# A change to a kernel

A Trainium2 kernel in raw Bass. Each change is traced through the code before it is run; then its result is given, and at the end why.

## The inputs

From the reference program:

~~~python
D_MODEL = 1024
BATCH = 1
SEQ = 512
DEPTH = 1
D_MIX = D_MODEL
D_HG = D_MIX // 2
HG_HEAD_DIM = 128
HG_HEADS = D_HG // HG_HEAD_DIM
D_RG = D_MIX - D_HG
RG_BLOCKS = 8
RG_BLOCK_DIM = D_RG // RG_BLOCKS
RG_CONV_W = 4
RG_CONV_LEFT = RG_CONV_W // 2
RG_C = 8.0
D_FF = 2816
CHUNK = 64
EPS = 1e-6
N_MOD = 9
IN_COLS = 5 * D_HG + 2 * D_RG
kernel_name = "hymba_hgrn2_rglru_macaron_adaln"
~~~

The reference program's inputs, by name, type and shape:

~~~text
x: float32 [1, 512, 1024]
c: float32 [1, 1024]
w_ada: float32 [1, 1024, 9216]
b_ada: float32 [1, 9216]
ffn1_norm: float32 [1, 1024]
ffn1_w1: float32 [1, 1024, 2816]
ffn1_w3: float32 [1, 1024, 2816]
ffn1_w2: float32 [1, 2816, 1024]
mix_norm: float32 [1, 1024]
w_in: float32 [1, 1024, 3584]
hg_lb_fwd: float32 [2, 512]
hg_lb_bwd: float32 [2, 512]
hg_out_norm: float32 [1, 128]
rg_conv_w: float32 [1, 4, 512]
rg_conv_b: float32 [1, 512]
rg_wa_fwd: float32 [1, 8, 64, 64]
rg_ba_fwd: float32 [1, 512]
rg_wx_fwd: float32 [1, 8, 64, 64]
rg_bx_fwd: float32 [1, 512]
rg_lam_fwd: float32 [1, 512]
rg_wa_bwd: float32 [1, 8, 64, 64]
rg_ba_bwd: float32 [1, 512]
rg_wx_bwd: float32 [1, 8, 64, 64]
rg_bx_bwd: float32 [1, 512]
rg_lam_bwd: float32 [1, 512]
w_out: float32 [1, 1024, 1024]
ffn2_norm: float32 [1, 1024]
ffn2_w1: float32 [1, 1024, 2816]
ffn2_w3: float32 [1, 1024, 2816]
ffn2_w2: float32 [1, 2816, 1024]
final_norm: float32 [1024]
~~~

## The kernel

This version passes the check below. Parts that the changes do not touch are left out, as marked.

~~~python
from contextlib import ExitStack
import numpy as np
import concourse.bass as bass
from concourse import mybir
F32 = mybir.dt.float32
F32R = mybir.dt.float32r
U8 = mybir.dt.uint8
ALU = mybir.AluOpType
ACT = mybir.ActivationFunctionType
P = 128
T = 512
D = 1024
FF = 2816
KD = D // P
KF = FF // P
TC = T // P
HEADS = 4
RT = 4
N_MOD = 9
EPS = 1e-6
UNIT = KD * P
# ... lines 22 to 34 left out
EVACS = [sum(w != "v" for w, _ in Z_UNITS[:m + 1]) for m in range(len(Z_UNITS))]
TANH_MIN = -1.0 + 2.0 ** -24
OUT_BLOCKS = ([(k, o) for k in range(6) for o in range(4)] + [(k, o) for k in range(5) for o in (4, 5)]
              + [(k, o) for k in (6, 7) for o in range(4)] + [(k, o) for k in (5, 6, 7) for o in (4, 5)]
# ... lines 39 to 45 stand in the diff
_at = 0
for _name, _n in (("c", 8), ("b_ada", 72), ("norm0", 8), ("norm1", 8), ("norm2", 8), ("norm3", 8),
                  ("lb", 16), ("hg_norm", 1), ("conv_w", 16), ("conv_b", 4), ("ba", 8), ("bx", 8), ("lam", 8)):
# ... lines 49 to 51 left out
def build(nc, xt, wu, wada, vecs_in, bd_in, consts_in, out):
    with ExitStack() as ctx:
        place = [nc.sbuf_base + (-nc.sbuf_base) % 64]
        def at(name, shape, dt, offset):
            n = int(np.prod(shape[1:])) * (1 if dt == U8 else 4)
            return nc.alloc_sbuf_tensor_at(name, shape, dt, offset=offset), offset + (n + 63) // 64 * 64
        def sb(name, shape, dt=F32):
            t, place[0] = at(name, shape, dt, place[0])
            return t
        def sem(name):
            return ctx.enter_context(nc.semaphore(name))
        x = sb("x", [P, KD, T])
        h_at = place[0]
        hhi = sb("hhi", [P, KD, T], F32R)
        hlo = sb("hlo", [P, KD, T], F32R)
        raw = sb("raw", [P, 2, UNIT])
        whi = sb("whi", [P, 2, UNIT], F32R)
        wlo = sb("wlo", [P, 2, UNIT], F32R)
        vecs = sb("vecs", [P, N_VEC])
        ident = sb("ident", [P, P])
# ... lines 72 to 83 stand in the diff
        lbm, omh = small[:, 16:24], small[:, 24:32]
        nomh, omk = small[:, 120:128], small[:, 128:136]
        half_b, half_gain = small[:, 56:72], small[:, 72:73]
        arena = place[0]
        off = arena
        early, off = at("early", [P, BLOCKS, KD, T], F32, off)
        raw2, off = at("raw2", [P, 2, UNIT], F32, off)
        whi2, off = at("whi2", [P, 2, UNIT], F32R, off)
        wlo2, off = at("wlo2", [P, 2, UNIT], F32R, off)
        off = arena
        ghi, off = at("ghi", [P, KF, T], F32R, off)
        glo, off = at("glo", [P, KF, T], F32R, off)
        sq, off = at("sq", [P, 4, T], F32, off)
        silu_sb, off = at("silu_sb", [P, T], F32, off)
# ... lines 98 to 103 stand in the diff
        yhi, _ = at("yhi", [P, KD, T], F32R, h_at)
        ylo, _ = at("ylo", [P, KD, T], F32R, h_at + KD * T * 4)
        off = arena
        vn, off = at("vn", [P, TC, T], F32, off)
        pt, off = at("pt", [P, TC * TC, P], F32, off)
        w3, off = at("w3", [P, 2, 3, T], F32, off)
        cum, off = at("cum", [P, 2, 2, T], F32, off)
        dif, off = at("dif", [P, 2, 2, T], F32, off)
        dec, off = at("dec", [P, 2, 2, T], F32, off)
        qk, off = at("qk", [P, 2, 2, T], F32, off)
        lg, off = at("lg", [P, 2 * 517], F32, off)
        far, off = at("far", [P, 4, P], F32, off)
        tot, off = at("tot", [P, 2, TC], F32, off)
        etot, off = at("etot", [P, 2, 2, TC], F32, off)
        lgend, off = at("lgend", [P, TC], F32, off)
        masks, off = at("masks", [P, 7, P], U8, off)
        resets, off = at("resets", [P, T], F32, off)
        osb, osq = tmp[:, 0, :], tmp[:, 1, :]
        sg, off = at("sg", [P, HEADS, T], F32, off)
        xc, off = at("xc", [P, RT, T], F32, off)
        rxp, off = at("rxp", [P, RT, T + 4], F32, off)
        hr, _ = at("hr", [P, RT, T], F32, off - RT * (T + 4) * 4)
        gg, _ = at("gg", [P, RT, T], F32, off)
        ra, off = at("ra", [P, RT, T], F32, off)
        on, _ = at("on", [P, HEADS, T], F32, off)
        rt, off = at("rt", [P, RT, T], F32, off)
        ri, off = at("ri", [P, RT, T], F32, off)
        mask_f = dif[:].rearrange("p a l t -> p (a l t)")[:, 0:7 * P]
        a2 = tmp
        bd, off = at("bd", [P, 4, RT, P], F32, off)
# ... lines 134 to 142 stand in the diff
            return bank[(6, 6, 0, 6, 7)[n]][:, 0:TC]
        def rb(n):
            return bank[(7, 7, 1, 7, 7)[n]]
# ... lines 146 to 154 stand in the diff
        hi_done, lo_done, unit_used = sem("hi_done"), sem("lo_done"), sem("unit_used")
        ones_set, cs_done, small_done = sem("ones_set"), sem("cs_done"), sem("small_done")
        ada_added, mod_summed, mod_ready = sem("ada_added"), sem("mod_summed"), sem("mod_ready")
# ... lines 158 to 164 stand in the diff
        x_ready, out_ready, stored = sem("x_ready"), sem("out_ready"), sem("stored")
        masks_set = sem("masks_set")
        v_copied, z_evac, rxp_zero = sem("v_copied"), sem("z_evac"), sem("rxp_zero")
        conv_step, xc_ready = sem("conv_step"), sem("xc_ready")
        gates_summed, gate_evac, tanh_done, a_done = sem("gates_summed"), sem("gate_evac"), sem("tanh_done"), sem("a_done")
        a2_done, one_a2, root_done = sem("a2_done"), sem("one_a2"), sem("root_done")
        rg_step, rg_scanned = sem("rg_step"), sem("rg_scanned")
        clamped, k_done, ln_done = sem("clamped"), sem("k_done"), sem("ln_done")
        cum_step, cum_ready, tot_ready, etot_done = sem("cum_step"), sem("cum_ready"), sem("tot_ready"), sem("etot_done")
# ... lines 174 to 180 stand in the diff
            return vecs[:, VEC[name] + i:VEC[name] + i + n]
        def mod(name, i=0, n=1):
            m = MODS.index(name) * KD + i
            return mods[:, m:m + n]
        SHIFT = ("sh1", "sh2", "sh3")
        STEPS = 4 + len(LEVELS)
        STEPS_AT = ([[0], [1, 2]] + [[g + 1] for g in range(2, 10)],
                    [[0, 1], [2], [3, 4], [5, 6], [7], [8, 9], [10]])
        QG_COUNT = {z: 1 + sum(w in "qg" for w, _ in Z_UNITS[:m]) for m, z in enumerate(Z_UNITS) if z[0] in "qg"}
# ... lines 190 to 201 left out
        def _(sp_):
            sp_.dma_start(vecs[:], vecs_in).then_inc(vecs_loaded, 16)
            sp_.dma_start(ident[:], consts_in[:, 0:P]).then_inc(vecs_loaded, 16)
# ... lines 205 to 208 left out
            for q in range(BLOCKS):
                for i in range(4):
                    n = 4 * q + i
                    sp_.dma_start(early[:, q, 2 * i:2 * i + 2, :].rearrange("p k c -> p (k c)"), wada[n]
                                  ).then_inc(first_loaded[n], 16)
# ... lines 214 to 217 left out
            with sp_.Fori(2, N_UNITS // 2) as j:
                for s in range(2):
                    sp_.wait_ge(lo_done, 2 * j + (s - 1))
# ... lines 221 to 227 left out
        def _(pool):
            def add_squares(n, part):
                if part == 0:
                    pool.wait_ge(sq_done, KD * n + 4)
                    nc.gpsimd.tensor_tensor(sq[:, 0:2, :], sq[:, 0:2, :], sq[:, 2:4, :], ALU.add).then_inc(sq_added, 1)
                    pool.wait_ge(sq_added, 4 * n + 1)
                    nc.gpsimd.tensor_tensor(sq[:, 0, :], sq[:, 0, :], sq[:, 1, :], ALU.add).then_inc(sq_added, 1)
                else:
                    pool.wait_ge(sq_done, KD * n + 6)
                    nc.gpsimd.tensor_tensor(sq[:, 0, :], sq[:, 0, :], sq[:, 1, :], ALU.add).then_inc(sq_added, 1)
# ... lines 238 to 258 stand in the diff
                if k >= 4:
                    pool.wait_ge(ada_added, k - 3)
                pool.dma_start(ada[:, k % 4, :], wada[16 + k]).then_inc(ada_loaded[k % 4], 16)
            with pool.Fori(3, N_MOD) as j:
# ... lines 263 to 269 left out
            pool.wait_ge(sq_used, 3 * 2)
# ... lines 271 to 282 left out
            for h in range(HEADS):
# ... lines 284 to 291 left out
                for i, hw in enumerate(LEVELS):
# ... lines 293 to 299 left out
                    nc.gpsimd.tensor_tensor(d5[:, :, :, 0, :], ref, c5[:, :, :, 0, :],
                                            ALU.subtract).then_inc(dif_done, 1)
# ... lines 302 to 310 left out
        def _(act):
            def hi(j, slot):
                act.wait_ge(raw_loaded[slot], 16 if isinstance(j, int) and j == 0 else 16 * j)
                if not (isinstance(j, int) and j == 0):
                    act.wait_ge(unit_used, 2 * j + (slot - 1))
                nc.scalar.activation(whi[:, slot, :], raw[:, slot, :], ACT.Copy).then_inc(hi_done, 1)
            def hi_u(u):
                if u < N_UNITS:
                    hi(u // 2, u % 2)
            def square(n, d):
                act.wait_ge(x_ready, KD * (n - 1) + d + 1)
                act.wait_ge(sq_used, 3 * n + (d >= 4))
                nc.scalar.activation(sq[:, d % 4, :], x[:, d, :], ACT.Square).then_inc(sq_done, 1)
            def root(n):
                act.wait_ge(sq_used, 3 * (n + 1))
                nc.scalar.activation(rms[:], sums(n), ACT.Sqrt, bias=epst[:], scale=1.0 / D).then_inc(rms_done, 1)
            def first_square(d):
                act.wait_ge(x_loaded[d // 2], 16)
                nc.scalar.activation(sq0[:, d, :], x[:, d, :], ACT.Square).then_inc(sq_done, 1)
            def hi_extra(slot):
# ... lines 331 to 350 stand in the diff
                    nc.scalar.activation(hhi[:, d, :], tmp[:, d % 2, :], ACT.Identity,
                                         bias=mod(SHIFT[n], d)).then_inc(hhi_done, 1)
            def hi_second(slot):
                act.wait_ge(raw_loaded[slot], 32)
                act.wait_ge(unit_used, slot + 1)
                nc.scalar.activation(whi[:, slot, :], raw[:, slot, :], ACT.Copy).then_inc(hi_done, 1)
            def up_step(n, f, fp, i):
                j = (U_FFN1, U_FFN2)[n] // 2 + 2 * i + fp
                is_early = isinstance(f, int) and KF * n + f < 2
                if not is_early:
                    hi(j + 1, 0)
# ... lines 362 to 366 left out
                nc.scalar.activation(silu_sb[:], bank[fp], ACT.Silu).then_inc(silu_done, 1)
# ... lines 368 to 372 left out
                nc.scalar.activation(ghi[:, bass.ds(f, 1), :].rearrange("p a t -> p (a t)"), g32[:],
                                     ACT.Copy).then_inc(ghi_done, 1)
# ... lines 375 to 381 left out
            def ffn_down(n):
                norm = (1, 3)[n]
                u0 = (U_FFN1, U_FFN2)[n] + 2 * KF
                if n == 0:
                    act.wait_ge(small_done, 1)
                    nc.scalar.activation(small[:, 32:40], small[:, 32:40], ACT.Exp).then_inc(cs_done, 1)
                    nc.scalar.activation(small[:, 40:56], small[:, 40:56], ACT.Exp).then_inc(cs_done, 1)
                nc.scalar.preload_act_table(ACT.Sqrt)
                for half in range(2):
                    u = u0 + HALF_UNITS * half
                    hi_u(u + 2)
                    if half:
                        for d in range(4):
                            square(norm, d)
                    with act.Fori(0, (PAIR_UNITS if half else HALF_UNITS - 1) // 2) as i:
                        for s in range(2):
                            v = u + 3 + s
                            hi(i + v // 2, v % 2)
                for d in range(4, KD):
                    if d < 7:
                        hi_u(u + PAIR_UNITS + d - 2)
                    square(norm, d)
# ... lines 404 to 424 stand in the diff
            h_upper(1)
            zi = {u: m for m, u in enumerate(Z_UNITS)}
            def z_bank(m):
                act.wait_ge(unit_used, U_MIX + m + 1)
                return bank[m % 2]
            def z_post(m):
                what, i = Z_UNITS[m]
                hi_u(U_MIX + m + 2)
                if what == "v":
                    if i == 3:
                        act.wait_ge(unit_used, U_MIX + m + 1)
                        for c in range(TC):
                            nc.scalar.activation(vn[:, c, :], bank[2 + c], ACT.Copy, scale=0.5).then_inc(v_copied, 1)
                    return
                src = z_bank(m)
                if what == "rx":
                    nc.scalar.activation(rxp[:, i, 2:2 + T], src, ACT.Copy).then_inc(z_evac, 1)
                elif what == "g":
                    nc.scalar.activation(sg[:, i, :], src, ACT.Tanh, scale=0.5).then_inc(z_evac, 1)
                elif what == "gate":
                    act.wait_ge(rg_scanned, RT + i + 1)
                    nc.scalar.activation(gg[:, i, :], src, ACT.Copy).then_inc(z_evac, 1)
                else:
# ... lines 448 to 450 left out
                    slot = {"f": 0, "q": 1, "b": 2}[what]
                    nc.scalar.activation(w3[:, i % 2, slot, :], src, ACT.Tanh, scale=0.5).then_inc(z_evac, 1)
            def logs(h):
                if h:
                    act.wait_ge(cum_ready, 2 * h)
                for lane in range(2):
                    c = 4 * lane + h
                    act.wait_ge(clamped, 2 * h + lane + 1)
                    nc.scalar.activation(lg[:, 517 * lane:517 * lane + T], w3[:, h % 2, 2 * lane, :], ACT.Ln,
                                         bias=lbm[:, c:c + 1], scale=omh[:, c:c + 1]).then_inc(ln_done, 1)
                for lane in range(2):
# ... lines 462 to 464 left out
                    nc.scalar.activation(k, k, ACT.Identity, bias=omk[:, c:c + 1],
                                         scale=nomh[:, c:c + 1]).then_inc(k_done, 1)
            def gate_post(dr, ct):
# ... lines 468 to 471 left out
                nc.scalar.activation(ra[:, ct, :], bank[gate_bank(dr, ct)], ACT.Tanh, bias=half_b[:, gi:gi + 1],
                                     scale=0.5).then_inc(gate_evac, 1)
                nc.scalar.activation(ri[:, ct, :], bank[gate_bank(dr, ct) + 1], ACT.Tanh, bias=half_b[:, 8 + gi:9 + gi],
                                     scale=0.5).then_inc(gate_evac, 1)
                act.wait_ge(gate_evac, 2 * gi + 1)
                nc.scalar.activation(rt[:, ct, :], ra[:, ct, :], ACT.Tanh, bias=sp4[:, gi:gi + 1],
                                     scale=sp4[:, gi:gi + 1]).then_inc(tanh_done, 1)
            def rg_exp(dr, ct):
                gi = RT * dr + ct
                act.wait_ge(tanh_done, gi + 1)
                nc.scalar.activation(ra[:, ct, :], ra[:, ct, :], ACT.Exp, bias=nsp4[:, gi:gi + 1],
                                     scale=nsp4[:, gi:gi + 1]).then_inc(a_done, 1)
# ... lines 484 to 501 left out
            def block_copy(h, s):
# ... lines 503 to 510 left out
                else:
                    p4 = pt[:].rearrange("p (a b) t -> p a b t", a=TC)
                    dst = {1: p4[:, 0:2, 2:4, :], 2: p4[:, 2:4, 0:2, :], 3: pt[:, 0:16:5, :]}[s]
# ... lines 514 to 525 left out
            def o_root(h):
                act.wait_ge(osum_done, h + 1)
                nc.scalar.activation(rms[:], sums(4), ACT.Sqrt, bias=epst[:],
                                     scale=1.0 / P).then_inc(orms_done, 1)
# ... lines 530 to 619 left out
        def _(dve):
            def lo(j, slot):
                dve.wait_ge(hi_done, 2 * j + (slot + 1))
                nc.vector.tensor_tensor(wlo[:, slot, :], raw[:, slot, :], whi[:, slot, :],
                                        ALU.subtract).then_inc(lo_done, 1)
# ... lines 625 to 627 left out
            def ada_add(j, k):
# ... lines 629 to 631 left out
                dst = acc
                if k == 7:
                    dst = fin
# ... lines 635 to 639 left out
                else:
                    nc.vector.scalar_tensor_tensor(dst[:], ada[:, k % 4, :], cs[:, k:k + 1], acc[:], ALU.mult,
                                                   ALU.add).then_inc(ada_added, 1)
            def mod_bias(j):
                dve.wait_ge(mod_summed, j - 1)
                nc.vector.tensor_tensor(mods[:, bass.ds(8 * j, 8)], modp, vecs[:, bass.ds(8 * j + VEC["b_ada"], 8)],
                                        ALU.add).then_inc(mod_ready, 1)
            def add_first_squares(i):
                dve.wait_ge(sq_done, 4 * i + 4)
                a = 4 * i
                nc.vector.tensor_tensor(sq0[:, a:a + 2, :], sq0[:, a:a + 2, :], sq0[:, a + 2:a + 4, :], ALU.add
# ... lines 651 to 673 stand in the diff
                                        of_block(vecs[:, VEC["b_ada"]:VEC["b_ada"] + 2 * KD], q), ALU.add
                                        ).then_inc(block_ready, 1)
                dve.wait_ge(block_ready, 2 * q + 1)
                d = 2 * q
                nc.vector.scalar_tensor_tensor(scale[:, d:d + 2], mod("sc1", d, 2), 1.0, vec("norm0", d, 2), ALU.add,
                                               ALU.mult).then_inc(block_ready, 1)
            def first_tmp(d):
# ... lines 681 to 705 stand in the diff
                for d in range(KD + 1):
                    if d < KD:
                        if d >= 2:
                            dve.wait_ge(hlo_done, KD * n + d - 1)
                        nc.vector.scalar_tensor_tensor(tmp[:, d % 2, :], x[:, d, :], scale[:, KD * n + d:KD * n + d + 1],
                                                       rb(n), ALU.mult, ALU.mult).then_inc(htmp_done, 1)
                    if d:
                        dve.wait_ge(hhi_done, KD * n + d)
                        nc.vector.scalar_tensor_tensor(hlo[:, d - 1, :], tmp[:, (d - 1) % 2, :], mod(SHIFT[n], d - 1),
                                                       hhi[:, d - 1, :], ALU.add, ALU.subtract).then_inc(hlo_done, 1)
            def up_step(n, f, fp, i, mod_j=None):
# ... lines 717 to 727 left out
                nc.vector.tensor_tensor(g32[:], silu_sb[:], bank[2 + fp], ALU.mult).then_inc(gate_prod, 1)
# ... lines 729 to 731 left out
                nc.vector.tensor_tensor(glo[:, bass.ds(f, 1), :].rearrange("p a t -> p (a t)"), g32[:],
                                        ghi[:, bass.ds(f, 1), :].rearrange("p a t -> p (a t)"),
                                        ALU.subtract).then_inc(glo_done, 1)
                for k in ks[2:4]:
                    ada_add(mod_j, k)
            def update(n, d, src):
# ... lines 738 to 742 left out
                nc.vector.scalar_tensor_tensor(x[:, d, :], src, gates[:, KD * n + d:KD * n + d + 1], x[:, d, :],
                                               ALU.mult, ALU.add).then_inc(x_ready, 1)
            def columns(n):
# ... lines 746 to 749 left out
                if sc:
                    nc.vector.scalar_tensor_tensor(scale[:, KD * (n + 1):KD * (n + 2)], mod(sc, 0, KD), 1.0,
                                                   vec(f"norm{n + 1}", 0, KD), ALU.add, ALU.mult).then_inc(cols_ready, 1)
            def ffn_down(n):
# ... lines 754 to 756 left out
                for half in range(2):
                    u = u0 + HALF_UNITS * half
                    lo_u(u + 2)
                    if n == 0 and half == 0:
                        small_values()
                    if half:
                        for d in range(4):
                            update(branch, d, bank[4 + d])
                    with dve.Fori(0, (PAIR_UNITS if half else HALF_UNITS - 1) // 2) as i:
                        for s in range(2):
                            v = u + 3 + s
                            lo(i + v // 2, v % 2)
                for d in range(4, KD):
# ... lines 770 to 779 stand in the diff
                chain[0] += 1
                ins.then_inc(cum_step, 1)
                dve.wait_ge(cum_step, chain[0])
            lam, y_, ym, s_, s2, q_ = (small[:, 8 * i:8 * i + 8] for i in (10, 4, 11, 12, 13, 14))
            lb_e, t8, t9 = small[:, 40:56], small[:, 120:128], small[:, 128:136]
            step(nc.vector.tensor_scalar(lam, vec("lam", 0, 8), -1.0, None, ALU.mult))
            step(nc.vector.tensor_tensor(y_, lam, vec("lam", 0, 8), ALU.min))
            lb0, lb1 = vec("lb", 0, 8), vec("lb", 8, 8)
            step(nc.vector.tensor_tensor(t8, lb0, lb1, ALU.max))
# ... lines 789 to 795 stand in the diff
                step(nc.vector.tensor_tensor(s2, s_, s_, ALU.mult))
                step(nc.vector.tensor_scalar(q_, s2, 1.0 / 17, None, ALU.mult))
                for o in (15, 13, 11, 9, 7, 5, 3):
                    step(nc.vector.scalar_tensor_tensor(q_, q_, 1.0 / o, s2, ALU.add, ALU.mult))
                step(nc.vector.scalar_tensor_tensor(q_, q_, 1.0, s_, ALU.add, ALU.mult))
                step(nc.vector.tensor_scalar(lam, lam, 0.0, None, ALU.max))
                step(nc.vector.scalar_tensor_tensor(q_, q_, 2.0, lam, ALU.mult, ALU.add))
                step(nc.vector.tensor_scalar(nsp4, q_, -4.0, None, ALU.mult))
                step(nc.vector.tensor_scalar(sp4, q_, 4.0, None, ALU.mult))
                step(nc.vector.tensor_scalar(half_b, vec("ba", 0, 16), 0.5, None, ALU.mult))
                step(nc.vector.tensor_scalar(half_gain, vec("hg_norm"), 0.5, None, ALU.mult))
                step(nc.vector.tensor_tensor(t8, lb_e[:, 0:8], lb_e[:, 8:16], ALU.add))
# ... lines 808 to 810 left out
                step(nc.vector.tensor_tensor(t9, lb_e[:, 0:8], lb_e[:, 8:16], ALU.add))
                step(nc.vector.tensor_tensor(t9, t9, lb_e[:, 0:8], ALU.subtract))
                step(nc.vector.tensor_scalar(omh, t9, -0.5, 0.5, ALU.mult, ALU.add))
                step(nc.vector.tensor_tensor(lbm, t9, omh, ALU.add))
# ... lines 815 to 838 stand in the diff
                up_step(0, 2 + fp, fp, 1, 2)
            with dve.Fori(2, 8) as i:
                for fp in range(2):
# ... lines 842 to 890 left out
            def z_post(m):
                what, i = Z_UNITS[m]
                lo_u(U_MIX + m + 2)
                if what in "qg":
                    dst = w3[:, i % 2, 1, :] if what == "q" else sg[:, i, :]
# ... lines 896 to 1004 left out
            for r in range(HEADS):
# ... lines 1006 to 1012 left out
                for g, steps in enumerate(gaps):
# ... lines 1014 to 1019 left out
                        z_post(first + g // 2 - 1)
                    if r == 3 and g in (3, 5):
                        lo_u(U_OUT + g // 2 + 1)
# ... lines 1023 to 1029 stand in the diff
                        one_minus_a2(1, g - 5)
                    if r == 1 and g in (5, 8):
                        recur(1, g // 8)
                    if r == 2 and g in (2, 4):
# ... lines 1034 to 1042 left out
                if r < 3:
                    far_scores(r + 1)
                    z_post(first + 4)
                else:
# ... lines 1047 to 1053 stand in the diff
            columns(1)
            dve.wait_ge(cols_ready, 4)
            for d in range(KD):
# ... lines 1057 to 1063 stand in the diff
                up_step(1, fp, fp, 0)
            with dve.Fori(1, KF // 2) as i:
                for fp in range(2):
                    up_step(1, 2 * i + fp, fp, i)
            ffn_down(1)
            dve.wait_ge(rb_done, 4)
            for d in range(KD):
                nc.vector.scalar_tensor_tensor(outt[:, d, :], x[:, d, :], vec("norm3", d), rb(3), ALU.mult,
                                               ALU.mult).then_inc(out_ready, 1)
        @block.tensor
        def _(pe):
            def three(dst, slot, col, rhi, rlo, start, stop, up=whi, low=wlo):
# ... lines 1076 to 1079 left out
            def up_step(n, f, fp, i):
                j = (U_FFN1, U_FFN2)[n] // 2 + 2 * i + fp
                if isinstance(f, int) and f == 0:
                    for t in range(KD + 2):
                        for s, k in ((0, t), (1, t - 2)):
                            if not 0 <= k < KD:
                                continue
                            if k == 0:
                                pe.wait_ge(lo_done, 2 * j + 1 + s)
                            if s == 0:
                                pe.wait_ge(hlo_done, KD * (0, 2)[n] + k + 1)
# ... lines 1091 to 1119 left out
            def ffn_down(n):
# ... lines 1121 to 1147 left out
                for d in range(4):
                    v = u0 + HALF_UNITS + PAIR_UNITS + d
                    pe.wait_ge(lo_done, v + 1)
# ... lines 1151 to 1154 left out
            def norm_sums(n, part):
                if part == 0 and n:
                    pe.wait_ge(x_ready, KD * (n - 1) + 4)
                if part < 2:
                    pe.wait_ge(sq_added, 4 * n + 2 + 2 * part)
                else:
                    pe.wait_ge(sq_done, KD * n + 8)
                slot = (0, 0, 3)[part]
                for c in range(TC):
                    ins = nc.tensor.matmul(sums(n)[:, c:c + 1], sq[:, slot, c * P:(c + 1) * P], ones[:, 0:1],
                                           start=(part == 0 and c == 0), stop=(part == 2), skip_group_check=True)
                ins.then_inc(sq_used, 1)
            def keep_busy(b, n):
                for _ in range(n):
                    nc.tensor.matmul(bank[b][:, 0:P], ident[:], ones[:], start=True, stop=True)
            def norm_turn(n, b):
                norm_sums(n, 1)
                keep_busy(b, 3)
                norm_sums(n, 2)
                keep_busy(b, 5)
# ... lines 1175 to 1203 stand in the diff
                for c in range(TC):
                    ins = nc.tensor.matmul(sums(0)[:, c:c + 1], sq0[:, 4 * i, c * P:(c + 1) * P], ones[:, 0:1],
                                           start=(i == 0 and c == 0), stop=(i == 1), skip_group_check=True)
                ins.then_inc(sq_used, 1 + i)
            def first_unit(u, ks):
                pe.wait_ge(lo_done, u + 1)
                up, low = ((whi, wlo), (whi2, wlo2))[u // 2]
                for k in ks:
                    pe.wait_ge(hlo_done, k + 1)
                    ins = three(bank[2 * (u % 2) + u // 2], u % 2, k * P, hhi[:, k, :], hlo[:, k, :], k == 0, k == KD - 1,
# ... lines 1214 to 1248 stand in the diff
            for fp in range(2):
                up_step(0, 2 + fp, fp, 1)
            up_step(0, 4, 0, 2)
# ... lines 1252 to 1263 left out
            def z_half(m, part):
                u = U_MIX + m
                what, i = Z_UNITS[m]
                if part == 0:
                    pe.wait_ge(lo_done, u + 1)
                if what == "v":
                    k = 2 * i + part
                    if i == 0:
                        pe.wait_ge(hlo_done, KD + k + 1)
                    elif part == 0:
                        pe.wait_ge(hlo_done, KD + 2 * i + 2)
                    a, b = (w[:, u % 2, part * T:(part + 1) * T] for w in (whi, wlo))
                    for c in range(TC):
                        dst, cc = bank[2 + c], slice(c * P, (c + 1) * P)
# ... lines 1278 to 1306 left out
            def scores(h, s):
# ... lines 1308 to 1312 left out
                dst = bank[4 + (STEPS * h + s) % 2]
# ... lines 1314 to 1332 left out
            def pv(h):
# ... lines 1334 to 1340 left out
                for c in range(TC):
                    ins = nc.tensor.matmul(bank[6], vn[:, c, h * P:(h + 1) * P],
                                           pt[:, 4 * c:4 * c + 4, :].rearrange("p b t -> p (b t)"), start=(c == 0),
                                           stop=(c == TC - 1))
                ins.then_inc(pv_done, 1)
            def o_sums(h):
                pe.wait_ge(osq_done, h + 1)
                if h:
                    pe.wait_ge(on_done, h)
                for c in range(TC):
                    ins = nc.tensor.matmul(sums(4)[:, c:c + 1], osq[:, c * P:(c + 1) * P], ones[:, 0:1], start=True,
# ... lines 1352 to 1360 stand in the diff
                    u = U_OUT + n // 8
                    if n % 8 == 0:
                        pe.wait_ge(lo_done, u + 1)
# ... lines 1364 to 1472 left out
~~~

## The check

Each version is built for the chip and then run in the instruction-level simulator with its race detector on. The run must end, and the outputs must be finite and agree with the reference within bounds. A version can fail by a data race, a semaphore race, a deadlock, NaN or inf, wrong values, a read of memory that it has not written, or a refusal by the build. The simulator fills memory that was never written with NaN and refuses most reads of bytes that still belong to an earlier tile.

## Change 1, to the kernel above

~~~diff
--- before.py
+++ after.py
@@ -39,7 +39,7 @@
               + [(k, o) for o in (6, 7) for k in range(KD)])
 Z_COLUMN = {"q": 0, "f": 512, "b": 1024, "v": 1536, "g": 2048, "rx": 2560, "gate": 3072}
 BLOCKS = 4
-ON_PE = (4, 2, 2, 0)
+COLUMNS = 32
 MODS = ("sc1", "sh1", "g1", "sh2", "sc2", "g2", "sh3", "sc3", "g3")
 MOD_AT = {"sh1": 0, "sc1": 1, "g1": 2, "sh2": 3, "sc2": 4, "g2": 5, "sh3": 6, "sc3": 7, "g3": 8}
 VEC = {}
@@ -72,12 +72,12 @@
         ones = sb("ones", [P, P])
         epst = sb("epst", [P, 1])
         cs = sb("cs", [P, KD])
+        cs32 = sb("cs32", [P, KD, COLUMNS])
         mods = sb("mods", [P, N_MOD * KD])
         scale = sb("scale", [P, 3 * KD])
         gates = sb("gates", [P, 3 * KD])
         rms = sb("rms", [P, TC])
         rinv = sb("rinv", [P, TC])
-        diag = sb("diag", [P, TC, P])
         tmp = sb("tmp", [P, 2, T])
         small = sb("small", [P, 136])
         sp4, nsp4 = small[:, 0:8], small[:, 8:16]
@@ -98,6 +98,7 @@
         g32, off = at("g32", [P, T], F32, off)
         sq0, _ = at("sq0", [P, KD, T], F32, off)
         ada, off = at("ada", [P, 4, D], F32, off)
+        rows, _ = at("rows", [P, 2, T], F32, off)
         acc, off = at("acc", [P, D], F32, off)
         fin, off = at("fin", [P, D], F32, off)
         outt, _ = at("outt", [P, KD, T], F32, arena)
@@ -134,9 +135,8 @@
         psum = ctx.enter_context(nc.psum_tensor("psum", [P, 8, T], F32))
         bank = [psum[:, b, :] for b in range(8)]
         modp = psum[:, 5, 0:8]
-        xr, rbs = sq, g32
         def modq(q):
-            return bank[(5, 4)[q % 2]][:, 0:4]
+            return bank[6][:, 4 + 4 * q:8 + 4 * q]
         def of_block(t, q):
             return t[:, 0:2 * KD].rearrange("p (m d) -> p m d", m=2)[:, :, 2 * q:2 * q + 2]
         def sums(n):
@@ -146,9 +146,8 @@
         vecs_loaded, mix_loaded = sem("vecs_loaded"), sem("mix_loaded")
         x_loaded = [sem(f"x_loaded{i}") for i in range(4)]
         first_loaded = [sem(f"first_loaded{i}") for i in range(4 * BLOCKS)]
-        first_added, block_summed, block_ready, xr_done = (sem("first_added"), sem("block_summed"), sem("block_ready"),
-                                                           sem("xr_done"))
-        rb_copied = sem("rb_copied")
+        rows_done, rows_copied, rows_added = sem("rows_done"), sem("rows_copied"), sem("rows_added")
+        block_summed, block_ready, cs32_zero = sem("block_summed"), sem("block_ready"), sem("cs32_zero")
         extra_loaded = [sem(f"extra_loaded{i}") for i in range(2)]
         ada_loaded = [sem(f"ada_loaded{i}") for i in range(4)]
         raw_loaded = [sem(f"raw_loaded{i}") for i in range(2)]
@@ -158,7 +157,7 @@
         cols_ready = sem("cols_ready")
         sq_done, sq_added, sq_used = sem("sq_done"), sem("sq_added"), sem("sq_used")
         rms_done, rinv_done = sem("rms_done"), sem("rinv_done")
-        diag_done, rb_done, htmp_done = sem("diag_done"), sem("rb_done"), sem("htmp_done")
+        rb_done, htmp_done = sem("rb_done"), sem("htmp_done")
         hhi_done, hlo_done = sem("hhi_done"), sem("hlo_done")
         zq_done, gelu_done = sem("zq_done"), sem("gelu_done")
         silu_done, gate_prod, ghi_done, glo_done = sem("silu_done"), sem("gate_prod"), sem("ghi_done"), sem("glo_done")
@@ -174,7 +173,7 @@
         dif_done, dec_done, qk_done, far_done = sem("dif_done"), sem("dec_done"), sem("qk_done"), sem("far_done")
         scored, blk_copied, blk_masked = sem("scored"), sem("blk_copied"), sem("blk_masked")
         pv_done, osb_done, osq_done, osum_done = sem("pv_done"), sem("osb_done"), sem("osq_done"), sem("osum_done")
-        orms_done, orinv_done, odiag_done, orb_done = sem("orms_done"), sem("orinv_done"), sem("odiag_done"), sem("orb_done")
+        orms_done, orinv_done, orb_done = sem("orms_done"), sem("orinv_done"), sem("orb_done")
         on_step, on_done, yrg_done, yhi_done, y_ready = (sem("on_step"), sem("on_done"), sem("yrg_done"),
                                                          sem("yhi_done"), sem("y_ready"))
         def vec(name, i=0, n=1):
@@ -238,21 +237,6 @@
                     pool.wait_ge(sq_done, KD * n + 7)
                     pool.wait_ge(sq_added, 4 * n + 3)
                     nc.gpsimd.tensor_tensor(sq[:, 0, :], sq[:, 0, :], sq[:, 2, :], ALU.add).then_inc(sq_added, 1)
-            def lower(u, raw, up, low):
-                pool.wait_ge(hi_done, u + 1)
-                nc.gpsimd.tensor_tensor(low[:, u % 2, :], raw[:, u % 2, :], up[:, u % 2, :], ALU.subtract
-                                        ).then_inc(lo_done, 1)
-            def x_rooted(d):
-                nc.gpsimd.tensor_tensor(xr[:, d - 4, :], x[:, d, :], rbs[:], ALU.mult).then_inc(xr_done, 1)
-            for u in range(2):
-                lower(u, raw, whi, wlo)
-            pool.wait_ge(rb_copied, 1)
-            x_rooted(4)
-            x_rooted(5)
-            for u in range(2, 4):
-                lower(u, raw2, whi2, wlo2)
-            x_rooted(6)
-            x_rooted(7)
             pool.wait_ge(sq_added, 4)
             pool.wait_ge(first_loaded[-1], 16)
             for k in range(8):
@@ -331,20 +315,14 @@
                 act.wait_ge(extra_loaded[slot], 16)
                 nc.scalar.activation(whi2[:, slot, :], raw2[:, slot, :], ACT.Copy).then_inc(hi_done, 1)
             def first_h(d):
-                q = d // 2
-                if d < 4:
-                    act.wait_ge(block_ready, 2 * q + 1)
-                    act.wait_ge(htmp_done, d + 1)
-                    nc.scalar.activation(hhi[:, d, :], tmp[:, d % 2, :], ACT.Identity, bias=mod("sh1", d)
-                                         ).then_inc(hhi_done, 1)
-                else:
-                    act.wait_ge(block_ready, 2 * q + 2)
-                    act.wait_ge(xr_done, d - 3)
-                    nc.scalar.activation(hhi[:, d, :], xr[:, d - 4, :], ACT.Identity, bias=mod("sh1", d),
-                                         scale=scale[:, d:d + 1]).then_inc(hhi_done, 1)
-                    act.wait_ge(hlo_done, d - 1)
-                    nc.scalar.activation(tmp[:, d % 2, :], xr[:, d - 4, :], ACT.Identity, bias=mod("sh1", d),
-                                         scale=scale[:, d:d + 1]).then_inc(htmp_done, 1)
+                act.wait_ge(block_ready, 2 * (d // 2) + 1)
+                act.wait_ge(htmp_done, d + 1)
+                nc.scalar.activation(hhi[:, d, :], tmp[:, d % 2, :], ACT.Identity, bias=mod("sh1", d)).then_inc(hhi_done, 1)
+            def rows_copy(q):
+                act.wait_ge(rows_done, 2 * q + 1)
+                if q >= 2:
+                    act.wait_ge(block_summed, q - 1)
+                nc.scalar.activation(rows[:, q % 2, :], bank[4], ACT.Copy).then_inc(rows_copied, 1)
             def h_upper(n):
                 for d in range(KD):
                     act.wait_ge(htmp_done, KD * n + d + 1)
@@ -404,21 +382,29 @@
                 root(norm)
                 hi_u(u + HALF_UNITS + 1)
             act.wait_ge(vecs_loaded, 32)
+            act.wait_ge(cs32_zero, 1)
+            nc.scalar.activation(cs32[:, :, 0], vec("c", 0, 8), ACT.Silu).then_inc(cs_done, 1)
             nc.scalar.activation(cs[:], vec("c", 0, 8), ACT.Silu).then_inc(cs_done, 1)
             nc.scalar.preload_act_table(ACT.Sqrt)
             for d in range(KD):
                 first_square(d)
             act.wait_ge(ones_set, 2)
+            rows_copy(0)
             root(0)
             hi(0, 0)
+            hi(0, 1)
             first_h(0)
-            hi(0, 1)
             first_h(1)
-            act.wait_ge(htmp_done, 2)
-            nc.scalar.activation(rbs[:], rb(0), ACT.Copy).then_inc(rb_copied, 1)
+            rows_copy(1)
             hi_extra(0)
             hi_extra(1)
-            for d in range(2, KD):
+            for d in range(2, 4):
+                first_h(d)
+            rows_copy(2)
+            for d in range(4, 6):
+                first_h(d)
+            rows_copy(3)
+            for d in range(6, 8):
                 first_h(d)
             ffn_up(0)
             ffn_down(0)
@@ -651,23 +637,10 @@
                                         ).then_inc(sq_added, 1)
                 dve.wait_ge(sq_added, 2 * i + 1)
                 nc.vector.tensor_tensor(sq0[:, a, :], sq0[:, a, :], sq0[:, a + 1, :], ALU.add).then_inc(sq_added, 1)
-            def block_add(q, k):
-                n = sum(KD - ON_PE[i] for i in range(q)) + k - ON_PE[q]
-                half = slice(T * (q % 2), T * (q % 2) + T)
-                dve.wait_ge(first_loaded[4 * q + k // 2], 16)
-                dst = acc[:, half]
-                if k == KD - 1:
-                    dst = fin[:, half]
-                    if q >= 2:
-                        dve.wait_ge(block_summed, q - 1)
-                if k == ON_PE[q]:
-                    if q >= 2:
-                        dve.wait_ge(first_added, n)
-                    nc.vector.tensor_scalar(dst, early[:, q, k, :], cs[:, k:k + 1], None, ALU.mult).then_inc(first_added, 1)
-                else:
-                    dve.wait_ge(first_added, n)
-                    nc.vector.scalar_tensor_tensor(dst, early[:, q, k, :], cs[:, k:k + 1], acc[:, half], ALU.mult,
-                                                   ALU.add).then_inc(first_added, 1)
+            def rows_add(q):
+                dve.wait_ge(rows_done, 2 * q + 2)
+                dve.wait_ge(rows_copied, q + 1)
+                nc.vector.tensor_tensor(rows[:, q % 2, :], rows[:, q % 2, :], bank[5], ALU.add).then_inc(rows_added, 1)
             def block_columns(q):
                 dve.wait_ge(block_summed, q + 1)
                 nc.vector.tensor_tensor(of_block(mods, q), modq(q).rearrange("p (m d) -> p m d", m=2),
@@ -681,25 +654,20 @@
                 dve.wait_ge(block_ready, 2 * (d // 2) + 2)
                 if d >= 2:
                     dve.wait_ge(hlo_done, d - 1)
-                    dve.wait_ge(rb_copied, 1)
                 nc.vector.scalar_tensor_tensor(tmp[:, d % 2, :], x[:, d, :], scale[:, d:d + 1],
-                                               rb(0) if d < 2 else rbs[:], ALU.mult,
+                                               rb(0), ALU.mult,
                                                ALU.mult).then_inc(htmp_done, 1)
             def first_lower(d):
                 dve.wait_ge(hhi_done, d + 1)
-                if d < 4:
-                    nc.vector.scalar_tensor_tensor(hlo[:, d, :], tmp[:, d % 2, :], mod("sh1", d), hhi[:, d, :], ALU.add,
-                                                   ALU.subtract).then_inc(hlo_done, 1)
-                else:
-                    dve.wait_ge(htmp_done, d + 1)
-                    nc.vector.tensor_tensor(hlo[:, d, :], tmp[:, d % 2, :], hhi[:, d, :], ALU.subtract
-                                            ).then_inc(hlo_done, 1)
-            def rms_inverse(n, done, r_done, d_done):
+                nc.vector.scalar_tensor_tensor(hlo[:, d, :], tmp[:, d % 2, :], mod("sh1", d), hhi[:, d, :], ALU.add,
+                                               ALU.subtract).then_inc(hlo_done, 1)
+            def lower_extra(slot):
+                dve.wait_ge(hi_done, 3 + slot)
+                nc.vector.tensor_tensor(wlo2[:, slot, :], raw2[:, slot, :], whi2[:, slot, :], ALU.subtract
+                                        ).then_inc(lo_done, 1)
+            def rms_inverse(n, done, r_done):
                 dve.wait_ge(done, n + 1)
                 nc.vector.reciprocal(rinv[:], rms[:]).then_inc(r_done, 1)
-                dve.wait_ge(r_done, n + 1)
-                nc.vector.tensor_tensor(diag[:], ident[:].unsqueeze(1).broadcast_to([P, TC, P]),
-                                        rinv[:].unsqueeze(2).broadcast_to([P, TC, P]), ALU.mult).then_inc(d_done, 1)
             def h_split(n):
                 dve.wait_ge(rb_done, n + 1)
                 dve.wait_ge(cols_ready, 2 * n)
@@ -770,10 +738,11 @@
                     if d < 7:
                         lo_u(u + PAIR_UNITS + d - 2)
                     update(branch, d, bank[d - 4])
-                rms_inverse((1, 3)[n], rms_done, rinv_done, diag_done)
+                rms_inverse((1, 3)[n], rms_done, rinv_done)
                 lo_u(u + HALF_UNITS + 1)
             nc.vector.memset(ones[:], 1.0).then_inc(ones_set, 1)
             nc.vector.memset(epst[:], EPS).then_inc(ones_set, 1)
+            nc.vector.memset(cs32[:], 0.0).then_inc(cs32_zero, 1)
             dve.wait_ge(vecs_loaded, 32)
             chain = [0]
             def step(ins):
@@ -789,7 +758,7 @@
             step(nc.vector.tensor_tensor(lb_e[:, 0:8], lb0, t8, ALU.subtract))
             nc.vector.tensor_tensor(lb_e[:, 8:16], lb1, t8, ALU.subtract).then_inc(small_done, 1)
             def small_values():
-                dve.wait_ge(cs_done, 3)
+                dve.wait_ge(cs_done, 4)
                 step(nc.vector.tensor_scalar(ym, y_, 2.0, None, ALU.add))
                 step(nc.vector.reciprocal(s_, ym))
                 step(nc.vector.tensor_tensor(s_, s_, y_, ALU.mult))
@@ -815,24 +784,24 @@
                 nc.vector.tensor_scalar(nomh, omh, -1.0, None, ALU.mult)
                 nc.vector.tensor_scalar(omk, lbm, -1.0, 1.0, ALU.mult, ALU.add).then_inc(small_done, 1)
             add_first_squares(0)
-            dve.wait_ge(cs_done, 1)
-            block_add(0, 4)
             add_first_squares(1)
-            for k in range(5, KD):
-                block_add(0, k)
-            rms_inverse(0, rms_done, rinv_done, diag_done)
-            block_columns(0)
-            dve.wait_ge(rb_done, 1)
+            rms_inverse(0, rms_done, rinv_done)
+            rows_add(0)
+            lo(0, 0)
             for q in range(BLOCKS):
-                if q:
-                    for k in range(ON_PE[q], KD):
-                        block_add(q, k)
-                    block_columns(q)
-                if q < 2:
-                    first_tmp(2 * q)
-                    first_tmp(2 * q + 1)
+                block_columns(q)
+                if q == 0:
+                    dve.wait_ge(rb_done, 1)
+                first_tmp(2 * q)
+                first_tmp(2 * q + 1)
                 first_lower(2 * q)
                 first_lower(2 * q + 1)
+                if q == 0:
+                    lo(0, 1)
+                if q < 3:
+                    rows_add(q + 1)
+                if q in (0, 1):
+                    lower_extra(q)
             for fp in range(2):
                 up_step(0, fp, fp, 0)
             for fp in range(2):
@@ -1023,7 +992,7 @@
                     if r < 3 and g == 7:
                         sum_logs(r + 1)
                     if r and g == (6 if r == 3 else 5):
-                        rms_inverse(r - 1, orms_done, orinv_done, odiag_done)
+                        rms_inverse(r - 1, orms_done, orinv_done)
                     if 0 < r < 3 and g == 7:
                         o_norm(r - 1)
                     if r == 0 and 5 <= g < 9:
@@ -1047,7 +1016,7 @@
                     o_norm(2)
                     lo_u(U_OUT + 4)
             y_lower(6)
-            rms_inverse(3, orms_done, orinv_done, odiag_done)
+            rms_inverse(3, orms_done, orinv_done)
             o_norm(3)
             lo_u(U_OUT + 5)
             y_lower(7)
@@ -1057,7 +1026,7 @@
                 if d in (0, 4, 7):
                     lo_u(U_OUT + (6 if d == 0 else 7 if d == 4 else 8))
                 update(1, d, bank[d])
-            rms_inverse(2, rms_done, rinv_done, diag_done)
+            rms_inverse(2, rms_done, rinv_done)
             lo_u(U_OUT + 9)
             h_split(2)
             for fp in range(2):
@@ -1175,29 +1144,35 @@
                 norm_rb(n)
                 if n < 3:
                     keep_busy(b, 11)
+            def spread_roots(dst):
+                for c in range(TC):
+                    ins = nc.tensor.matmul(dst[:, c * P:(c + 1) * P], rinv[:, c:c + 1].broadcast_to([P, P]), ident[:],
+                                           start=True, stop=True)
+                return ins
             def norm_rb(n):
-                pe.wait_ge(diag_done, n + 1)
-                nc.tensor.matmul(rb(n), ones[:], diag[:].rearrange("p c t -> p (c t)"), start=True,
-                                 stop=True).then_inc(rb_done, 1)
+                pe.wait_ge(rinv_done, n + 1)
+                spread_roots(rb(n)).then_inc(rb_done, 1)
             pe.wait_ge(vecs_loaded, 32)
             pe.wait_ge(ones_set, 2)
-            pe.wait_ge(sq_done, 1)
-            def block_direct(q, k):
+            def block_rows(q, r):
                 pe.wait_ge(cs_done, 1)
-                pe.wait_ge(first_loaded[4 * q + k // 2], 16)
-                if q >= 2 and k == 0:
-                    pe.wait_ge(block_ready, 2 * q - 3)
+                if q:
+                    pe.wait_ge((rows_copied, rows_added)[r], q)
+                for g in range(4):
+                    k = 4 * r + g
+                    pe.wait_ge(first_loaded[4 * q + k // 2], 16)
+                    at_ = slice(COLUMNS * g, COLUMNS * g + COLUMNS)
+                    ins = nc.tensor.matmul(bank[4 + r][at_, :], cs32[:, k, :], early[:, q, k, :], start=True, stop=True,
+                                           tile_position=(0, COLUMNS * g))
+                ins.then_inc(rows_done, 1)
+            def block_sums(q):
+                pe.wait_ge(rows_added, q + 1)
+                pe.wait_ge(rms_done, 1)
+                if q:
+                    pe.wait_ge(block_ready, 2 * q - 1)
                 for c in range(4):
-                    nc.tensor.matmul(modq(q)[:, c:c + 1], early[:, q, k, c * P:(c + 1) * P], cs[:, k:k + 1],
-                                     start=(k == 0 and c == 0), stop=False, skip_group_check=True)
-            def block_sums(q):
-                pe.wait_ge(first_added, sum(KD - n for n in ON_PE[:q + 1]))
-                if q >= 2:
-                    pe.wait_ge(block_ready, 2 * q - 3)
-                for c in range(4):
-                    ins = nc.tensor.matmul(modq(q)[:, c:c + 1], fin[:, T * (q % 2) + c * P:T * (q % 2) + (c + 1) * P],
-                                           ones[:, 0:1], start=(ON_PE[q] == 0 and c == 0), stop=(c == 3),
-                                           skip_group_check=True)
+                    ins = nc.tensor.matmul(modq(q)[:, c:c + 1], rows[:, q % 2, c * P:(c + 1) * P], ones[:, 0:1], start=True,
+                                           stop=True)
                 ins.then_inc(block_summed, 1)
             def first_norm_sums(i):
                 pe.wait_ge(sq_added, 2 * i + 2)
@@ -1214,35 +1189,32 @@
                                 up, low)
                 if KD - 1 in ks:
                     ins.then_inc(unit_used, 1)
-            keep_busy(7, 16)
-            block_direct(0, 0)
-            block_direct(0, 1)
+            keep_busy(7, 26)
             first_norm_sums(0)
-            block_direct(0, 2)
-            block_direct(0, 3)
+            keep_busy(7, 2)
+            block_rows(0, 0)
             first_norm_sums(1)
             keep_busy(7, 4)
+            norm_rb(0)
+            block_rows(0, 1)
             block_sums(0)
-            norm_rb(0)
-            keep_busy(4, 10)
+            block_rows(1, 0)
             first_unit(0, range(0, 2))
-            block_direct(1, 0)
-            block_direct(1, 1)
+            block_rows(1, 1)
             first_unit(1, range(0, 2))
             block_sums(1)
-            block_direct(2, 0)
-            block_direct(2, 1)
-            for k in range(2, 4):
-                for u in range(2):
-                    first_unit(u, range(k, k + 1))
+            block_rows(2, 0)
+            first_unit(0, range(2, 4))
+            block_rows(2, 1)
+            first_unit(1, range(2, 4))
+            block_sums(2)
             first_unit(2, range(0, 4))
-            block_sums(2)
-            first_unit(3, range(0, 4))
-            for k in range(4, 6):
-                for u in range(2):
-                    first_unit(u, range(k, k + 1))
+            block_rows(3, 0)
+            block_rows(3, 1)
+            first_unit(3, range(0, 2))
             block_sums(3)
-            for u in range(2, 4):
+            first_unit(3, range(2, 4))
+            for u in range(4):
                 first_unit(u, range(4, 6))
             for u in range(4):
                 first_unit(u, range(6, 8))
@@ -1352,9 +1324,8 @@
                                            stop=True)
                 ins.then_inc(osum_done, 1)
             def o_rb(h):
-                pe.wait_ge(odiag_done, h + 1)
-                nc.tensor.matmul(rb(4), ones[:], diag[:].rearrange("p c t -> p (c t)"), start=True,
-                                 stop=True).then_inc(orb_done, 1)
+                pe.wait_ge(orinv_done, h + 1)
+                spread_roots(rb(4)).then_inc(orb_done, 1)
             def out_blocks(first, behind):
                 for n in range(first, behind):
                     k, o = OUT_BLOCKS[n]
~~~

### Trace

1. Hunks in order.
- `ON_PE` is replaced by `COLUMNS = 32`. `cs32` [P, 8, 32] is added and `diag` removed.
- `rows` [P, 2, T] is placed at the offset of `acc`. `xr` and `rbs` go, and `modq(q)` moves to bank 6, columns 4+4q to 8+4q.
- Semaphores `rows_done`, `rows_copied`, `rows_added` and `cs32_zero` come in. `first_added`, `xr_done`, `rb_copied`, `diag_done` and `odiag_done` go.
- Pool loses `lower`, `x_rooted` and their waits.
- ACT gets one form of `first_h`, `rows_copy`, and two `cs_done` increments at the start.
- DVE gets `rows_add`, `lower_extra`, a shorter `rms_inverse`, a `cs32` memset and a new first loop.
- PE gets `spread_roots`, `block_rows`, a new `block_sums` and a new start order.

2. Operands of `block_rows`. For r=0, g=0..3 the outputs are `bank[4][32g:32g+32, :]`, from a [128, 32] stationary and a [128, 512] moving operand. The output's start partition 32g agrees with `tile_position=(0, COLUMNS * g)`, as the Trainium skill on TensorE requires, and 512 fp32 is one bank. Row 32g carries block row k=4r+g weighted by `cs32[:, k, 0]`, and the other 31 rows are zero. The memset covers `cs32`, ACT waits `cs32_zero`, and PE waits `cs_done` 1, which is the strided Silu. All 128 rows of the bank are written. Summing banks 4 and 5 over partitions gives all eight k, so the values are right.

3. `cs_done`. The increments are now cs32, cs, Exp, Exp, so `small_values` waits 4. Is `cs` itself safe in `ada_add`, since DVE's `cs_done` wait went? DVE waits for `hhi_done` in `first_lower`, and ACT makes those increments after the `cs` Silu on its FIFO queue. The kernel already relies on a later same-engine increment covering an earlier instruction (`nomh` before `omk`). This closes.

4. Bank 6 holds `sums(0)` in columns 0:4 and `modq` in columns 4:20. A `start=True` there clears the bits of the accumulating sums; is that group finished? `block_sums` waits `rms_done` 1, after ACT has read the sums. Against DVE's read of the previous modq, q=1 waits `block_ready` 1 and q=3 waits 5, each the first increment of block q-1. Each column has one matmul, so cleared bits lose no sum, only bits and not data.

5. `spread_roots`: out[m, n] = sum over k of rinv[k, c]·I[k, n] = rinv[n, c], the wanted broadcast. PE waits `rinv_done` n+1, and `rinv` is rewritten by the next `rms_inverse`. For norms 1 and 2, `h_split(n)` waits `rb_done` n+1 first, and for norm 0 DVE's first loop waits `rb_done` 1. For the heads an `o_norm` stands between; its waits are left out. In bank 7, `sums(4)` is read before `orms_done`, which precedes `orinv_done`, so ACT's read ends before PE writes the same bank.

6. Banks 4, 5 and 7 at the start. `block_rows(q, 0)` waits `rows_copied` q and `block_rows(q, 1)` waits `rows_added` q, covering the ACT and DVE reads. `rows` slot q%2 is reused at q=2 after `block_summed` 1 and at q=3 after 2. Bank 7 holds `rb(0)` until DVE's `first_tmp(7)`; PE's printed writes after `norm_rb(0)` go to banks 0 to 6. `acc` lies over `rows`, but DVE passes `block_summed` 4 in `block_columns(3)` before any `ada_add`.

7. Deadlock walk.
- PE signals `rows_done` 1, then the sums. ACT copies and takes the root, DVE inverts, PE does `norm_rb(0)` and `block_rows(0, 1)`, and DVE adds. `block_sums(0)` then frees block 0.
- q=0: DVE's `rows_add(1)` needs `rows_done` 4, behind `first_unit(0, 0..1)`, which needs `hlo_done` 2 and `lo_done` 1, both already issued. `lower_extra(0)` needs `hi_done` 3, behind `rows_copy(1)`, which needs `rows_done` 3, already signalled.
- q=1: `rows_add(2)` needs `rows_done` 6, behind `first_unit(0, 2..3)` with `hlo_done` 4, issued.
- q=2: `rows_add(3)` needs `rows_done` 8, behind `first_unit(2, 0..3)` with `lo_done` 3, issued. `block_sums(3)` follows `lo_done` 4 from `lower_extra(1)`.
No cycle appears.

8. The waits removed from Pool. What else did `pool.wait_ge(rb_copied, 1)` order? Pool's main stream after its helper definition now begins `pool.wait_ge(sq_added, 4)`, `pool.wait_ge(first_loaded[-1], 16)`, `for k in range(8):`, then for k<4 at once `pool.dma_start(ada[:, k % 4, :], wada[16 + k])`. The hunk's last line meets the next printed line, so no wait is hidden between them.

The addresses: `sq0, _ = at("sq0", [P, KD, T], F32, off)` and `ada, off = at("ada", [P, 4, D], F32, off)` share one offset. Both are 16 KiB per partition. `ada[:, 0]` covers `sq0[:, 0:2]` and `ada[:, 2]` covers `sq0[:, 4:6]`.

PE reads `sq0[:, 0]` in `first_norm_sums(0)` and `sq0[:, 4]` in `first_norm_sums(1)`. Their completion is signalled by `sq_used` 1 and then 3.

9. Does any path order those reads before the DMA writes? `sq_added` 4 is DVE's fourth add; it makes the data ready for PE and says nothing about PE having read it. DVE waits on no PE semaphore before it. `first_loaded[-1]` is SP's last early load; its printed loop has no wait. SP lines 205 to 208 are left out, but `first_norm_sums(1)` stands on PE behind `block_rows(0, 0)`, which needs `first_loaded[0]`, issued after those lines. A wait there for that sum would hang, so those lines cannot order the `sq0[:, 4]` read.

Previously `rb_copied` came from ACT after `htmp_done`, after `rb_done`, after the root, after `sq_used` 3, so the removed wait carried the order. The new Pool stream has nothing equivalent. `ada_added` starts at k=4, too late for slots 0 to 3.

10. Would timing hide it? The early loads total 8 MiB and probably finish after the sums, so values would likely be right. That is time, not order: a PE held back at `first_norm_sums(1)` could read modulation weights as squares. The race detector looks for missing order, so the overlap of PE's read with Pool's DMA write should be reported.

11. Ranking. Arithmetic, bank sharing and progress close in the printed lines. The one fault is the unordered reuse of `sq0` by `ada` after Pool's waits went, present on every schedule as a missing edge. The forecast is a data race in SBUF between `first_norm_sums` and the first `ada` loads; the remaining chance of a pass is that the detector judges by observed time.

Verdict before the run: it fails with a data race (chance of passing: 12 in 100).

### Result

The version failed with a data race.

~~~text
RaceCondition: Single-core race (core 0)
WRITE(ada_78) without proper synchronization with prior op READ(sq0_77) which is PE instruction #27, but this WRITE is only synchronized with PE instructions through #0. The current op is SDMA packets on SWDGE queue 0 (qPoolDynamic) engines 0,1,2,3,4,5,6,7,8,9,10,11,12,13,14,15 (#0 on engine 0).
Prior Instruction I-2790 :  PE Matmult wait:S[sq_added]>=2 out=[dt.float32@psum_set+3072:[[4096, 128], [1, 1]]] in=[dt.float32@ones_57_set:[[128, 128], [1, 1]], dt.float32@sq0_77_set:[[4096, 128], [1, 128]]] start_tensor_calc=True stop_tensor_calc=False tile_size=(128, 128) tile_position=(0, 0) 
Current Instruction I-184 :  PL DMACopy wait:S[first_loaded15]>=16 out=[dt.float32@ada_78_set:[[4096, 128], [1, 1024]]] in=[dt.float32@wada_set+2097152:[[1024, 128], [1, 1024]]] queue=qPoolDynamic mode=Copy oob_is_err=True cce_op=AluOpType.bypass single_packet=False ant_dge_precooked=False  update:S[ada_loaded0]+=16
~~~

## Trying a fix

Steps 8 to 10 found this fault: I-184, Pool's load into `ada_78`, waits only for `first_loaded15`, after `sq_added`, while PE's I-2790 reads `sq0_77`. Pool needs `sq_used` 3, which ends both `first_norm_sums`; a wait before the loop covers all four slots.

~~~diff
--- before.py
+++ after.py
@@ -239,4 +239,5 @@
                     nc.gpsimd.tensor_tensor(sq[:, 0, :], sq[:, 0, :], sq[:, 2, :], ALU.add).then_inc(sq_added, 1)
             pool.wait_ge(sq_added, 4)
+            pool.wait_ge(sq_used, 3)
             pool.wait_ge(first_loaded[-1], 16)
             for k in range(8):
~~~

`first_norm_sums(0)` adds 1 and `first_norm_sums(1)` adds 2, so count 3 puts every PE read of `sq0` before the four `ada` loads. Later increments of `sq_used` follow on PE, so they do not race with the wait. PE reaches count 3 without anything from Pool's loop, so no cycle arises. The risk left is a second race hidden by the first, likely among left-out lines; the printed chains for `rows`, `rinv` and banks 4 to 7 close. Chance of passing: 85 in 100.

The patched version passed the check.

The run confirms that no race, hang or wrong value remains in the simulator; the patched version was not run on a chip. The patch cures the fault: `sq_used` 3 comes after both `first_norm_sums` reads. It gives up the chance to load slot 0 once the first sums are read, and slots 1 and 3, whose parts of `sq0` PE does not read, before the sums. The kept `sq_added` 4 is implied by `sq_used` 3.

## Why change 1 failed

A buffer that shares its offset with another may be overwritten only by a write that is ordered after every access to the old contents; between engines a semaphore must give that order. `sq_added` is the producer's signal, `sq_used` the reader's. The message reports that this order was missing; the Trainium skill's architecture page agrees that engines are ordered only through semaphores. Before the change, `rb_copied` gave the order by way of `htmp_done`, `rb_done` and the root.

On a chip the order is equally absent, but the early loads (8 MiB, by way of `first_loaded15`) probably finish after the sums, so whether data would be damaged is unclear and not run.

The trace in hindsight. The forecast was right, and for the real cause. Steps 8 and 9 decided it. Step 9 proved only that SP's left-out lines 205 to 208 cannot order the second read, of `sq0[:, 4]`; the result settles the rest.

The sentence of step 6 "PE's printed writes after `norm_rb(0)` go to banks 0 to 6" holds for the start, which that step treats. Later `norm_rb(n)` writes `rb(n)`, which is bank 7 for n = 1 and 3, and `o_rb` writes `rb(4)`, also bank 7.

Step 5 left the waits of the heads' `o_norm` to omitted lines. So step 11 and the try said too much when they let bank sharing and the chain for `rinv` close in the printed lines: for the heads both rest on left-out lines and on the pass. The patched version's pass bears out the deadlock walk in the simulator.

To carry over. When a change deletes work on a queue, list every later access that its waits also ordered, above all DMA writes into a buffer placed at the same offset as another. A semaphore that says data was produced does not say that its reader has finished.
